# A change to a kernel

A Trainium2 kernel in raw Bass. Each change is traced through the code before it is run; then its result is given, and at the end why.

## The inputs

From the reference program:

~~~python
D_MODEL = 1024
BATCH = 1
SEQ = 2048
DEPTH = 1
EPS = 1e-6
HEAD_DIM = 64
GLA_HEADS = 4
GLA_DK = 48
GLA_DV = 96
GLA_WIDTH = GLA_HEADS * GLA_DV
GLA_GATE_RANK = 16
GLA_GATE_TEMP = 16.0
GLA_CHUNK = 64
LRU_WIDTH = 256
LRU_BLOCKS = 8
LRU_BLOCK = LRU_WIDTH // LRU_BLOCKS
LRU_C = 8.0
LRU_CONV = 4
SWA_HEADS = 6
SWA_WIDTH = SWA_HEADS * HEAD_DIM
DILATED_PATTERNS = ((128, 1), (512, 4), (2048, 16))
SWA_BLOCK = 128
ROPE_THETA = 500000.0
ROPE_DIM = HEAD_DIM // 4
MIX_WIDTH = GLA_WIDTH + LRU_WIDTH + SWA_WIDTH
FFN_DIM = 2816
FFN_CONV = 3
IN_SPLITS = (GLA_HEADS * GLA_DK, GLA_HEADS * GLA_DK, GLA_WIDTH, GLA_WIDTH, GLA_GATE_RANK,
             LRU_WIDTH, LRU_WIDTH, SWA_WIDTH, SWA_WIDTH, SWA_WIDTH)
IN_COLS = sum(IN_SPLITS)
kernel_name = 'hymba_style_gla_rglru_dilated_swa_trunk'
_drawn_inputs = setup_inputs
def setup_inputs(seed: int = 0) -> dict:
    key = jax.random.key(seed)
    ks = jax.random.split(key, 22)
    a0 = jax.random.uniform(ks[12], (DEPTH, LRU_WIDTH), jnp.float32, minval=0.9, maxval=0.999)
    a_base = a0 ** (1.0 / LRU_C)
    lru_lambda = jnp.log(a_base) - jnp.log1p(-a_base)
    return {
        'x': jax.random.normal(ks[0], (BATCH, SEQ, D_MODEL), jnp.float32),
        'norm_mix': _gain(ks[1], (DEPTH, D_MODEL)),
        'w_in': _normal(ks[2], (DEPTH, D_MODEL, IN_COLS), D_MODEL ** -0.5),
        'gla_w_gate': _normal(ks[3], (DEPTH, GLA_GATE_RANK, GLA_HEADS * GLA_DK), GLA_GATE_RANK ** -0.5),
        'gla_b_gate': _normal(ks[4], (DEPTH, GLA_HEADS * GLA_DK), 0.1),
        'gla_norm': _gain(ks[5], (DEPTH, GLA_DV)),
        'lru_conv_w': _normal(ks[6], (DEPTH, LRU_CONV, LRU_WIDTH), LRU_CONV ** -0.5),
        'lru_conv_b': _normal(ks[7], (DEPTH, LRU_WIDTH), 0.02),
        'lru_w_a': _normal(ks[8], (DEPTH, LRU_BLOCKS, LRU_BLOCK, LRU_BLOCK), LRU_BLOCK ** -0.5),
        'lru_b_a': _normal(ks[9], (DEPTH, LRU_WIDTH), 0.1),
        'lru_w_x': _normal(ks[10], (DEPTH, LRU_BLOCKS, LRU_BLOCK, LRU_BLOCK), LRU_BLOCK ** -0.5),
        'lru_b_x': _normal(ks[11], (DEPTH, LRU_WIDTH), 0.1),
        'lru_lambda': lru_lambda,
        'lru_norm': _gain(ks[13], (DEPTH, LRU_WIDTH)),
        'swa_norm': _gain(ks[14], (DEPTH, SWA_WIDTH)),
        'w_out': _normal(ks[15], (DEPTH, MIX_WIDTH, D_MODEL), MIX_WIDTH ** -0.5),
        'norm_ffn': _gain(ks[16], (DEPTH, D_MODEL)),
        'ffn_w_up': _normal(ks[17], (DEPTH, D_MODEL, 2 * FFN_DIM), D_MODEL ** -0.5),
        'ffn_conv_w': _normal(ks[18], (DEPTH, FFN_CONV, 2 * FFN_DIM), FFN_CONV ** -0.5),
        'ffn_conv_b': _normal(ks[19], (DEPTH, 2 * FFN_DIM), 0.02),
        'ffn_w_down': _normal(ks[20], (DEPTH, FFN_DIM, D_MODEL), FFN_DIM ** -0.5),
        'norm_final': _gain(ks[21], (D_MODEL,)),
    }
def setup_inputs(seed=0):
    import zlib
    import numpy as np
    out = dict(_drawn_inputs(seed))
    spreads = {}
    factors = {'gla_b_gate': 4.209, 'lru_b_a': 5.98, 'lru_b_x': 4.622, 'ffn_conv_b': 4.633}
    for name, (base, spread) in spreads.items():
        noise = np.random.default_rng([zlib.crc32(name.encode()), seed]).standard_normal(out[name].shape)
        drawn = base * np.exp(spread * noise) if base else spread * noise
        out[name] = __import__('jax').numpy.asarray(drawn.astype(out[name].dtype))
    for name, factor in factors.items():
        out[name] = (out[name] * factor).astype(out[name].dtype)
    return out
~~~

## The kernel

This version passes the check below. Parts that the changes do not touch are left out, as marked.

~~~python
from contextlib import ExitStack
import numpy as np
import concourse.bass as bass
from concourse import mybir
F32 = mybir.dt.float32
F32R = mybir.dt.float32r
BF16 = mybir.dt.bfloat16
ALU = mybir.AluOpType
ACT = mybir.ActivationFunctionType
AX = mybir.AxisListType
P = 128
D = 1024
KT = D // P
S = 2048
NB = 512
BLOCKS = S // NB
# ... lines 17 to 46 left out
def free_semaphores(nc, used):
# ... lines 48 to 62 left out
def mixer_front(nc, x_t, norm_gain, w_tiles, rope, proj_t, gate_w, gate_b, chunk_starts, causal, ident, gla_gain, lr_consts, lr_gate_w, mix_t,
                stored, first_in, qk_first, idb, ident_bf, mask, masks):
    with ExitStack() as ctx:
        used = []
        ctx.callback(free_semaphores, nc, used)
        def sb(name, shape, dt=F32):
            return ctx.enter_context(nc.sbuf_tensor(name, shape, dt))
        def sem(name):
            used.append(nc.alloc_semaphore(name))
            return used[-1]
# ... lines 73 to 79 left out
        rstd = sb("ip_rstd", [P, S])
# ... lines 81 to 141 left out
        consts_ready = sem("ip_consts_ready")
        hi_ready = sem("ip_hi_ready")
        x_ready = sem("ip_x_ready")
        square_ready = sem("ip_square_ready")
        added = sem("ip_added")
# ... lines 147 to 149 left out
        w_loaded = sem("ip_w_loaded")
# ... lines 151 to 154 left out
        product_done = sem("ip_product_done")
# ... lines 156 to 222 left out
        block = ctx.enter_context(nc.Block())
# ... lines 224 to 612 left out
        def _(dve):
# ... lines 614 to 714 left out
            def gl_decays(j):
# ... lines 716 to 726 left out
                dve.tensor_tensor(halves(to_mid[:, :, :]), halves(cum[:, :, :]), mid, ALU.subtract).then_inc(to_mid_ready, 1)
# ... lines 728 to 733 left out
                dve.tensor_tensor(k_end[:, j % 2, :, :], end, cum[:, :, :], ALU.subtract).then_inc(ends_ready, 1)
                border = cum[:, :, 63:64].to_broadcast([P, GP, 64])
                dve.tensor_tensor(qk_border[:, j % 2, :, 0:64], border, cum[:, :, 0:64], ALU.subtract).then_inc(ends_ready, 1)
                dve.tensor_tensor(qk_border[:, j % 2, :, 64:CH], cum[:, :, 64:CH], border, ALU.subtract).then_inc(ends_ready, 1)
# ... lines 738 to 855 left out
        def _(pe):
            pe.wait_ge(consts_ready, 2)
# ... lines 858 to 873 left out
            def project(n, first, last):
# ... lines 875 to 880 left out
                if last == KT:
                    ins.then_inc(product_done, 1)
            def sum_squares(b):
                pe.wait_ge(added, KT * (b + 1))
# ... lines 885 to 1028 left out
def dilated_attention(nc, proj_t, ident, swa_gain, v_scratch, o_scratch, mix_t, w_down, s_t,
                      proj_stored, first_in, qk_first, idb, mask, w_slabs, w_loaded, w_first_loaded, mix_loaded, out_stored, w_raw, mix_in, w_first, mix_fifth, mix_even_hi):
    with ExitStack() as ctx:
        used = []
        ctx.callback(free_semaphores, nc, used)
        def sb(name, shape, dt=F32):
            return ctx.enter_context(nc.sbuf_tensor("at_" + name, shape, dt))
        def sem(name):
            used.append(nc.alloc_semaphore("at_" + name))
            return used[-1]
# ... lines 1039 to 1058 left out
        def bank(name, n=1):
            return ctx.enter_context(nc.psum_tensor("at_" + name, [P, n * NB], F32))
# ... lines 1061 to 1104 left out
        block = ctx.enter_context(nc.Block())
# ... lines 1106 to 1159 left out
        def _(sp):
# ... lines 1161 to 1201 left out
            def store_weights(i):
                sp.wait_ge(w_summed, 4 * (i + 1))
                sp.dma_start(s_t[i], w_sums[:, i % W_RING, :, :]).then_inc(w_stored[i % W_RING], 16)
            def load_first_of_projection():
                for i in range(W_RING):
                    sp.wait_ge(w_stored[i], 16 * len(range(i, KP, W_RING)))
                sp.dma_start(w_raw[:, 0, :, 0:P], w_slabs[0, :, :, 0:P]).then_inc(w_first_loaded, 16)
                for k in range(4):
                    sp.dma_start(mix_in[:, k, :], mix_t[k, :, blk(0)]).then_inc(mix_loaded[k], 16)
                sp.dma_start(w_raw[:, 0, :, P:2 * P], w_slabs[0, :, :, P:2 * P]).then_inc(w_loaded[0], 16)
                sp.dma_start(mix_fifth[:, :], mix_t[4, :, blk(0)]).then_inc(mix_loaded[4], 16)
                sp.dma_start(w_raw[:, 1, :, :], w_slabs[1]).then_inc(w_loaded[1], 16)
            def store_out(b):
                sp.wait_ge(out_ready, 4 * (b + 1))
                sp.dma_start(mix_t[5:8, :, blk(b)].rearrange("g p s -> p g s"), out[:, b % 2, :, :]).then_inc(out_stored[b % 2], 16)
# ... lines 1217 to 1257 left out
        def _(pool):
# ... lines 1259 to 1271 left out
            def log_weights(i):
# ... lines 1273 to 1279 left out
                pool.tensor_tensor(weight[:, i % 2, 1, 0:n, :], low, theirs, ALU.subtract).then_inc(apart, 1)
                pool.tensor_tensor(weight[:, i % 2, 0, 0:n, :], low, mine, ALU.subtract).then_inc(apart, 1)
# ... lines 1282 to 1296 left out
            def sum_weights(i):
# ... lines 1298 to 1302 left out
                pool.tensor_tensor(at[:, 2, :], at[:, 0, :], at[:, 2, :], ALU.subtract).then_inc(w_summed, 1)
                pool.wait_ge(w_summed, 4 * i + 2)
                pool.tensor_tensor(at[:, 0, :], at[:, 3, :], at[:, 0, :], ALU.subtract).then_inc(w_summed, 1)
                pool.wait_ge(w_summed, 4 * i + 3)
                pool.tensor_tensor(at[:, 1, :], at[:, 1, :], at[:, 0, :], ALU.subtract).then_inc(w_summed, 1)
# ... lines 1308 to 1325 left out
        def _(act):
# ... lines 1327 to 1375 left out
            for j in range(TURNS + 5):
# ... lines 1377 to 1394 left out
                if j == TURNS + 1:
                    for k in range(4):
                        act.wait_ge(mix_loaded[k], 16)
                        act.activation(mix_even_hi[:, k, :], mix_in[:, k, :], ACT.Copy)
        @block.vector
        def _(dve):
# ... lines 1401 to 1442 left out
            def take_outputs(i):
# ... lines 1444 to 1448 left out
                if r == 0 and b >= 2:
                    dve.wait_ge(out_stored[b % 2], 16 * (b // 2))
# ... lines 1451 to 1616 left out
PAIRS = FFN // P
OUT_SLABS = KT // 2
HALVES = 2
# ... lines 1620 to 1622 left out
OC = KT // 2
KP = PAIRS // 2
KH = KT // 2
FFN_ORIGIN = 9344
RING_SLOTS = 11
# ... lines 1628 to 1639 stand in the diff
            used.append(nc.alloc_semaphore("op_" + name))
            return used[-1]
        sb("map", [P, 217600 // 4])
        def placed(name, shape, offset, dt=F32):
            return nc.alloc_sbuf_tensor_at("op_" + name, shape, dt, offset=origin + offset)
# ... lines 1645 to 1655 left out
        banks = [ctx.enter_context(nc.psum_tensor(f"op_bank{i}", [P, NB], F32)) for i in range(4)]
        sum_bank = ctx.enter_context(nc.psum_tensor("op_sum_bank", [P, NB], F32))
        consts_ready = sem("consts_ready")
# ... lines 1659 to 1665 left out
        product_done = sem("product_done")
        added = sem("added")
        square_ready = sem("square_ready")
        summed = sem("summed")
        sum_done = sem("sum_done")
        std_ready = sem("std_ready")
        rstd_ready = sem("rstd_ready")
        gain_in = sem("gain_in")
        normed = sem("normed")
# ... lines 1675 to 1682 stand in the diff
        def mix_at(n):
            return mix_fifth[:, :] if n == 4 else mix_in[:, n % RING, :]
        def mix_known(engine, n):
            if n == 4:
                engine.wait_ge(mix_loaded[4], 16)
            else:
                engine.wait_ge(mix_loaded[n % RING], 16 * (n // RING + (0 if n % RING == 0 and n else 1)))
        @block.sync
        def _(sp):
            def load_weights(n):
                sp.wait_ge(w_ready, n - 1)
                sp.dma_start(w_raw[:, n % 2, :, :], w_slabs[n]).then_inc(w_loaded[n % 2], 16)
            def load_mix(b):
                for k in range(0 if b else 5, KT):
                    n = KT * b + k
                    sp.wait_ge(mix_ready, n - RING + 1)
                    if n == 5:
                        for p in range(2):
                            sp.wait_ge(out_stored[p], 16 * BLOCKS // 2)
                    sp.dma_start(mix_at(n), mix_t[k, :, blk(b)]).then_inc(mix_loaded[n % RING], 16)
            def load_x(b):
# ... lines 1704 to 1706 left out
                if b == 2:
                    sp.wait_ge(product_done, 2)
                    sp.wait_ge(mix_ready, 5)
                sp.dma_start(xs[b], x_t[:, :, blk(b)]).then_inc(x_loaded[b % 2], 16)
            def load_first_of_ffn():
                sp.wait_ge(product_done, KT * 3)
                for o in range(7):
                    sp.wait_ge(h_stored[o], 16)
                for o in (B00, T1, T2, B10, T3, T4, B11):
                    if o == T3:
                        sp.wait_ge(x2_stored, 16 * 3)
                        sp.wait_ge(square_ready, KT * 3)
                    if o == B11:
                        sp.wait_ge(mix_ready, KT * BLOCKS)
                    sp.dma_start(h_raw[:, o, :, :], h_t[o]).then_inc(h_in[o], 16)
            def load_first_slabs():
                sp.wait_ge(w_ready, OUT_SLABS)
                for g in range(2):
                    sp.dma_start(slab[:, g, :, :], slabs[g]).then_inc(slab_in[g], 16)
            def store_h(o, at, done, count):
                sp.wait_ge(done, count)
                sp.dma_start(h_t[o], at).then_inc(h_stored[o], 16)
# ... lines 1729 to 1733 left out
            sp.dma_start(gain[:, :], norm_gain).then_inc(gain_in, 16)
            load_mix(1)
            load_x(2)
            for b in range(BLOCKS):
                sp.wait_ge(added, KT * (b + 1))
                sp.dma_start(x2_t[:, :, blk(b)], xs[b]).then_inc(x2_stored, 16)
                if b == 0:
                    load_mix(2)
                if b == 1:
                    store_h(B00, xs[0][:, 0:KH, :], normed, KH)
# ... lines 1744 to 1754 left out
        @block.scalar
        def _(act):
            def second_high():
                act.wait_ge(w_loaded[0], 16)
                act.activation(w_hi[:, :, P:2 * P], w_raw[:, 0, :, P:], ACT.Copy).then_inc(second_hi_ready, 1)
            def weights_high(n):
                act.wait_ge(w_loaded[n % 2], 16 * (n // 2 + 1))
                to = slice(n * 2 * P, (n + 1) * 2 * P if n else P)
                act.activation(w_hi[:, :, to], w_raw[:, n % 2, :, :] if n else w_raw[:, 0, :, 0:P], ACT.Copy).then_inc(w_hi_ready, 1)
            def high(b, ks):
                if b >= 2 and ks[0] == 0:
                    act.wait_ge(product_done, KT * (b - 1))
# ... lines 1767 to 1770 left out
            def square(b):
                for k in range(KT):
                    n = KT * b + k
                    act.wait_ge(added, n + 1)
                    if n >= 2:
                        act.wait_ge(summed, n - 1)
                    act.activation(squares[:, n % 2, :], xs[b][:, k, :], ACT.Square).then_inc(square_ready, 1)
                    if b == BLOCKS - 1 and k == 3:
                        high_first_of_ffn()
            def high_first_of_ffn():
                act.wait_ge(h_in[B00], 16)
                for i in range(KH):
                    act.activation(h_hi[:, i, :], h_raw[:, B00, i, :], ACT.Copy).then_inc(h_hi_ready, 1)
                act.wait_ge(slab_in[0], 16)
                act.activation(slot[:, 0, :], slab[:, 0, 0, :], ACT.Copy).then_inc(h_hi_ready, 1)
            def root(b):
                act.wait_ge(sum_done, b + 1)
                act.activation(rstd[:, blk(b)], sum_bank[:, :], ACT.Ln, bias=eps[:, :], scale=1.0 / D).then_inc(std_ready, 1)
                act.wait_ge(std_ready, b + 1)
                act.activation(rstd[:, blk(b)], rstd[:, blk(b)], ACT.Exp, scale=-0.5).then_inc(rstd_ready, 1)
# ... lines 1791 to 1800 left out
            act.wait_ge(consts_ready, 2)
# ... lines 1802 to 1809 left out
        @block.gpsimd
        def _(pool):
            def sums_of_first_slab():
                pool.wait_ge(slab_in[0], 16)
# ... lines 1814 to 1821 stand in the diff
                    if n == KT * BLOCKS - 4:
                        sums_of_first_slab()
                    pool.wait_ge(square_ready, n + 1)
                    if k:
                        pool.wait_ge(summed, n)
# ... lines 1827 to 1831 left out
                    ins.then_inc(summed, 1)
        @block.vector
        def _(dve):
            dve.memset(ones[:, :], 1.0).then_inc(consts_ready, 1)
            dve.memset(eps[:, :], EPS).then_inc(consts_ready, 1)
            def second_low():
                dve.wait_ge(second_hi_ready, 1)
                at = slice(P, 2 * P)
                dve.tensor_tensor(w_lo[:, :, at], w_raw[:, 0, :, P:], w_hi[:, :, at].bitcast(F32), ALU.subtract).then_inc(second_ready, 1)
            def weights_low(n):
                dve.wait_ge(w_hi_ready, n + 1)
                at = slice(n * 2 * P, (n + 1) * 2 * P if n else P)
                dve.tensor_tensor(w_lo[:, :, at], w_raw[:, n % 2, :, :] if n else w_raw[:, 0, :, 0:P], w_hi[:, :, at].bitcast(F32),
                                  ALU.subtract).then_inc(w_ready, 1)
            def low(b, k):
                n = KT * b + k
                dve.wait_ge(mix_hi_ready, n + 1)
                dve.tensor_tensor(mix_lo[b % 2][:, k, :], mix_at(n), mix_hi[b % 2][:, k, :].bitcast(F32),
                                  ALU.subtract).then_inc(mix_ready, 1)
# ... lines 1851 to 1860 left out
            def norm(b, k):
                if b == 0 and k == 0:
                    dve.wait_ge(gain_in, 16)
                if k == 0:
                    dve.wait_ge(rstd_ready, b + 1)
                    dve.wait_ge(x2_stored, 16 * (b + 1))
                dve.scalar_tensor_tensor(out=xs[b][:, k, :], in0=xs[b][:, k, :], scalar=gain[:, k:k + 1], in1=rstd[:, blk(b)],
                                         op0=ALU.mult, op1=ALU.mult).then_inc(normed, 1)
            def combine(o, k):
                first, second = xs[0], xs[1]
                if o == T1:
                    if k == 0:
                        dve.wait_ge(normed, 2 * KT)
                        dve.wait_ge(h_stored[B00], 16)
                    ins = dve.tensor_tensor(first[:, k, :], second[:, k, :], first[:, k, :], ALU.subtract)
                elif o == T3:
                    dve.wait_ge(t_ready, k + 1)
                    ins = dve.tensor_tensor(second[:, k, :], second[:, KH + k, :], second[:, k, :], ALU.subtract)
                elif o == T2:
# ... lines 1880 to 1882 left out
                    ins = dve.tensor_tensor(second[:, KH + k, :], second[:, KH + k, :], first[:, k, :], ALU.subtract)
                else:
                    if k == 0:
                        dve.wait_ge(h_stored[B10], 16)
                    dve.wait_ge(t_ready, 2 * KH + k + 1)
                    ins = dve.tensor_tensor(first[:, KH + k, :], first[:, KH + k, :], second[:, KH + k, :], ALU.subtract)
                ins.then_inc(t_ready, 1)
# ... lines 1890 to 1898 stand in the diff
                    n = KT * b + m
                    if b + 1 < BLOCKS:
                        low(b + 1, m)
                    dve.wait_ge(product_done, n + 1)
                    at = xs[b][:, m, :]
                    dve.tensor_tensor(at, banks[n % 4][:, :], at, ALU.add).then_inc(added, 1)
# ... lines 1905 to 1912 left out
        @block.tensor
        def _(pe):
            pe.wait_ge(consts_ready, 2)
            def sum_squares(b):
                pe.wait_ge(summed, KT * (b + 1))
# ... lines 1918 to 1920 left out
            for ks in (range(5), range(5, KT)):
                for m in range(2):
# ... lines 1923 to 1930 left out
                    if ks[0]:
                        ins.then_inc(product_done, 1)
            for b in range(BLOCKS):
                if b:
                    pe.wait_ge(mix_ready, KT * (b + 1))
                for m in range(KT):
# ... lines 1937 to 1939 left out
                    if n >= 4:
                        pe.wait_ge(added, n - 3)
# ... lines 1942 to 1945 left out
                    cols = slice(m * P, (m + 1) * P)
                    product(pe, banks[n % 4][:, :],
                            [w_hi[:, k, cols] for k in range(KT)], [w_lo[:, k, cols] for k in range(KT)],
                            [mix_hi[b % 2][:, k, :] for k in range(KT)],
# ... lines 1950 to 1960 stand in the diff
            used.append(nc.alloc_semaphore("ff_" + name))
            return used[-1]
        RING = RING_SLOTS
        SLOT = 2 * KH * P * 4
# ... lines 1965 to 1968 left out
        def placed(name, shape, offset, dt=F32):
            return nc.alloc_sbuf_tensor_at("ff_" + name, shape, dt, offset=origin + offset)
# ... lines 1971 to 1975 left out
        b_hi = [b_hi_first if o == B00 else placed(f"b_hi{o}", [P, KH, NB], (o if o < B00 else o - 1) * TILE, F32R) for o in range(7)]
# ... lines 1977 to 1992 left out
        banks = [ctx.enter_context(nc.psum_tensor(f"ff_bank{i}", [P, NB], F32)) for i in range(8)]
        out_rstd = rstd[:, 0:HALF]
        total = rstd[:, HALF:S]
        consts_in = sem("consts_in")
        gain_in = sem("gain_in")
        consts_ready = sem("consts_ready")
# ... lines 1999 to 2010 left out
        product_done = sem("product_done")
# ... lines 2012 to 2033 left out
        square_ready = sem("square_ready")
        totalled = sem("totalled")
        sum_done = sem("sum_done")
        tail_summed = sem("tail_summed")
        std_ready = sem("std_ready")
# ... lines 2039 to 2045 stand in the diff
        STEPS = len(DOWN) * KP
        RAW_FIVE = 65
        SUM_AT = {"S2": 0, "S4": 1, "S3": 2, "S1": 3}
# ... lines 2049 to 2063 left out
        def slot(half, m):
# ... lines 2065 to 2067 left out
        def raw_at(half, n, i):
            r = raw_number(half, n)
            return raw_ring[slot(half, r)][:, i, :] if r < 3 else spare[:, r - 3, i, :]
        def raw_before(half, n):
            return [m for m in range(n) if raw_number(half, m) == raw_number(half, n)][-1]
        def act_slot(half, n):
            return slot(half, 3 + 2 * (n % 4))
        def weight_slot(half, n):
            return slot(half, 4 + 2 * (n % 4))
# ... lines 2077 to 2096 left out
        NORM = [(B00, B00, 0, 0), (T3, "B01", 0, 1), (B11, B11, 1, 1), (B10, B10, 1, 0)]
        NORM_AT = {B00: 0, "B01": 1, B11: 2, B10: 3}
        T_AT = {T1: 0, T2: 1, T4: 2, T3: 3}
        HI = [B00, T1, T2, B10, T3, T4, B11]
        HI_AT = {o: i for i, o in enumerate(HI)}
        @block.sync
        def _(sp):
            def load_piece(half, i):
                at, _, kappa, b = NORM[i // KH]
                if i == 0:
                    sp.wait_ge(product_done, USES * half)
                sp.dma_start(b_raw[:, at, i % KH, :], x2_t[:, kappa * KH + i % KH, in_half(half, b)]).then_inc(x2_in[i // KH], 16)
            def load_slab(half, g):
# ... lines 2110 to 2115 left out
                sp.dma_start(raw[:, g % 2, :, :], slabs[g]).then_inc(slab_in[g % 2], 16)
            def store_a(half, g):
                sp.wait_ge(gated, PAIRS * half + g + 1)
                sp.dma_start(a_t[g, :, half * HALF:(half + 1) * HALF], y_val[:, :]).then_inc(a_stored, 16)
            def store_t(half, g):
                i, I = g // 2, KP * half + g // 2
                at = slice(half * NB, (half + 1) * NB)
                if g % 2 == 0:
                    sp.wait_ge(t_made, 4 * I + 1)
                    sp.dma_start(t_t[0, i, :, at], t_sum[:, 0, :]).then_inc(t_stored[0], 16)
                else:
                    for t in (1, 2):
                        sp.wait_ge(t_made, 4 * I + 1 + t)
                        sp.dma_start(t_t[t, i, :, at], t_sum[:, t, :]).then_inc(t_stored[t], 16)
                    sp.wait_ge(t_made, 4 * I + 4)
                    sp.dma_start(t_t[3, i, :, at], t_sum[:, 0, :]).then_inc(t_stored[0], 16)
            def load_step(half, n):
# ... lines 2133 to 2138 left out
                else:
                    sp.wait_ge(product_done, USES * half + (146 if n < 3 else USES))
# ... lines 2141 to 2154 left out
            def load_x(half, i):
# ... lines 2156 to 2164 left out
                sp.dma_start(x_of[b][:, k, :], x2_t[:, k, in_half(half, b)]).then_inc(x_in[2 * b + k // OC], 16)
            def store_out(half, b):
                for o in range(0, KT, OC):
                    sp.wait_ge(out_ready, 2 * KT * half + (0 if b else KT) + o + OC)
                    sp.dma_start(out_t[:, o:o + OC, in_half(half, b)], x_of[b][:, o:o + OC, :]).then_inc(out_stored[b], 16)
            sp.dma_start(conv_all[:, :, :, :], conv).then_inc(consts_in, 16)
            sp.dma_start(gain[:, :, :], gains).then_inc(gain_in, 16)
            sp.wait_ge(x2_stored, 16 * BLOCKS)
# ... lines 2173 to 2197 left out
            for b in range(HB):
                sp.wait_ge(out_stored[b], 32 * HALVES)
        @block.gpsimd
        def _(pool):
            def combine_b(o):
                for k in range(KH):
# ... lines 2204 to 2210 left out
                    elif o == T4:
                        pool.wait_ge(normed, 12 + k + 1)
                        pool.wait_ge(t_ready, 4 * T_AT[T2] + k + 1)
                        ins = pool.tensor_tensor(b_raw[:, T4, k, :], b_raw[:, B10, k, :], b_raw[:, T2, k, :], ALU.subtract)
                    else:
                        ins = pool.tensor_tensor(b_raw[:, T3, k, :], b_raw[:, B11, k, :], b_raw[:, T3, k, :], ALU.subtract)
                    ins.then_inc(t_ready, 1)
            def sums_of_slab(half, g):
                G = PAIRS * half + g
                pool.wait_ge(slab_in[g % 2], 16 * (PAIRS // 2 * half + g // 2 + 1))
# ... lines 2221 to 2227 left out
                pool.tensor_tensor(s12[:, 1, :], s12[:, 0, :], raw[:, g % 2, 0, :], ALU.subtract).then_inc(s_ready, 1)
                pool.tensor_tensor(raw[:, g % 2, 2, :], raw[:, g % 2, 0, :], raw[:, g % 2, 2, :], ALU.subtract).then_inc(s_ready, 1)
            def last_sum_of_slab(half, g):
# ... lines 2231 to 2233 left out
                pool.tensor_tensor(raw[:, g % 2, 1, :], raw[:, g % 2, 1, :], s12[:, 1, :], ALU.subtract).then_inc(s_ready, 1)
# ... lines 2235 to 2237 left out
            def set_halo(g, a):
                if g:
                    pool.wait_ge(gate_conv if a else val_conv, 2 * (PAIRS + g))
                else:
                    pool.wait_ge(out_stored[1], 32)
                pool.tensor_copy(u[:, a, 0:TAPS - 1], halo[:, g, a, :]).then_inc(halo_set, 1)
            def sums_of_gated(half, g):
                I = KP * half + g // 2
                pool.wait_ge(gated, PAIRS * half + g + 1)
                if half and g == 0:
                    pool.wait_ge(out_stored[0], 32)
                if g % 2 == 0:
                    if I:
                        pool.wait_ge(t_stored[0], 32 * I)
                    pool.tensor_tensor(t_sum[:, 0, :], y_val[:, blk(1)], y_val[:, blk(0)], ALU.subtract).then_inc(t_made, 1)
                else:
# ... lines 2254 to 2256 left out
                    pool.tensor_tensor(t_sum[:, 1, :], y_val[:, blk(1)], t_sum[:, 0, :], ALU.subtract).then_inc(t_made, 1)
                    pool.wait_ge(t_kept, I + 1)
                    pool.tensor_tensor(t_sum[:, 2, :], y_val[:, blk(1)], t_sum[:, 2, :], ALU.subtract).then_inc(t_made, 1)
                    pool.wait_ge(t_made, 4 * I + 2)
                    pool.wait_ge(t_stored[0], 16 * (2 * I + 1))
                    pool.tensor_tensor(t_sum[:, 0, :], y_val[:, blk(0)], t_sum[:, 1, :], ALU.subtract).then_inc(t_made, 1)
# ... lines 2263 to 2269 left out
            def totals(half, ts):
                for t in ts:
                    n = 4 * OC * half + t
                    b = final(t)[1]
                    pool.wait_ge(square_ready, n + 1)
# ... lines 2275 to 2278 left out
                            pool.wait_ge(normed, 4 * KH)
                        pool.tensor_copy(total[:, blk(b)], squares[:, t % 2, :]).then_inc(totalled, 1)
                    else:
# ... lines 2282 to 2287 stand in the diff
                    last_sum_of_slab(0, 0)
                    sums_of_slab(0, 1)
                for g in range(PAIRS):
# ... lines 2291 to 2321 left out
        @block.scalar
        def _(act):
            def high_b(half, i):
                o, k = HI[i // KH], i % KH
                if half == 0:
                    act.wait_ge(h_in[o], 16)
# ... lines 2328 to 2334 left out
            def high_w(half, m):
# ... lines 2336 to 2339 left out
                else:
                    act.wait_ge(slab_in[g % 2], 16 * (PAIRS // 2 * half + g // 2 + 1))
                if m >= RING:
                    act.wait_ge(product_done, USES * half + m - RING + 1)
                elif half:
                    j = slot(half, m)
# ... lines 2346 to 2349 left out
                act.activation(ring[slot(half, m)][:, 0, :], source(half, m), ACT.Copy).then_inc(w_hi_ready, 1)
            def keep(half, g, i):
                G = PAIRS * half + g
                act.wait_ge(product_done, use_at(half, ("A00", "S2", "S3")[i], g) + 1)
                if G:
                    act.wait_ge(moved, 4 * (G - 1) + (1, 4, 2)[i])
                if half and g == 0:
                    act.wait_ge(out_stored[1], 32)
                act.activation(e[:, i, :], banks[X[g % 2]][:, :], ACT.Copy).then_inc(e_ready[i], 1)
            def tap(half, g, a):
# ... lines 2360 to 2363 left out
                if G == 0 and a == 0:
                    act.wait_ge(x2_stored, 16 * BLOCKS)
                if G and a == 0:
                    act.wait_ge(t_made, t_count(G - 1))
                if G and a == 0 and G % 2:
                    I = G // 2
                    act.wait_ge(gated, G)
                    if half and g == 1:
                        act.wait_ge(out_stored[0], 32)
# ... lines 2373 to 2376 left out
                if half and g == 0:
                    act.wait_ge(totalled, 4 * OC)
                    act.wait_ge(out_stored[a], 32)
# ... lines 2380 to 2384 left out
            def high_step(half, n):
# ... lines 2386 to 2389 left out
                else:
                    act.wait_ge(product_done, USES * half + 148 + 2 * n)
# ... lines 2392 to 2398 left out
            def square(half, t):
# ... lines 2400 to 2406 left out
                act.activation(squares[:, t % 2, :], x_of[b][:, o, :], ACT.Square).then_inc(square_ready, 1)
            def root_of_projection():
                at = rstd[:, (BLOCKS - 1) * NB:]
# ... lines 2410 to 2413 left out
            def root(half, b):
# ... lines 2415 to 2417 left out
                else:
                    act.wait_ge(sum_done, n)
                act.activation(out_rstd[:, blk(b)], banks[SUM[b]][:, :], ACT.Ln, bias=eps[:, :], scale=1.0 / D).then_inc(std_ready, 1)
                act.wait_ge(std_ready, n)
# ... lines 2422 to 2427 stand in the diff
                        high_w(0, i)
                        if i == 6:
                            high_w(0, 7)
                        for k in range(KH):
# ... lines 2432 to 2434 left out
                    act.wait_ge(consts_ready, 2)
# ... lines 2436 to 2497 left out
        @block.vector
        def _(dve):
            dve.memset(ones[:, :], 1.0).then_inc(consts_ready, 1)
            dve.memset(eps[:, :], EPS).then_inc(consts_ready, 1)
            def norm_b(i):
                slot, _, kappa, b = NORM[i // KH]
# ... lines 2504 to 2511 left out
            def low_b(half, i):
# ... lines 2513 to 2517 left out
                dve.tensor_tensor(b_lo[:, o, k, :], b_raw[:, o, k, :], b_hi[o][:, k, :].bitcast(F32), ALU.subtract).then_inc(b_lo_ready, 1)
            def low_w(half, m):
# ... lines 2520 to 2522 left out
                dve.tensor_tensor(ring[at][:, 1, :], source(half, m), ring[at][:, 0, :].bitcast(F32),
                                  ALU.subtract).then_inc(w_lo_ready, 1)
            def move(half, g, q):
                G = PAIRS * half + g
                a, b = ((0, 0), (1, 1), (1, 0), (0, 1))[q]
                dve.wait_ge(product_done, use_at(half, ("A01", "S1", "A11", "S4")[q], g) + 1)
                dve.wait_ge(e_ready[(0, 2, 2, 1)[q]], G + 1)
                if half and g == 0:
                    dve.wait_ge(out_stored[1], 32)
# ... lines 2532 to 2565 left out
            def low_step(half, n):
                N = STEPS * half + n
                for i, to in enumerate((act_slot(half, n), weight_slot(half, n))):
                    dve.wait_ge(d_hi_ready, 2 * N + i + 1)
                    dve.tensor_tensor(ring[to][:, 1, :], raw_at(half, n, i), ring[to][:, 0, :].bitcast(F32),
                                      ALU.subtract).then_inc(d_lo_ready, 1)
# ... lines 2572 to 2589 left out
            for half in range(HALVES):
# ... lines 2591 to 2642 left out
                        low_w(1, m)
                drain(half, 5)
                if half == 0:
                    low_w(1, 8)
# ... lines 2647 to 2653 stand in the diff
                G = PAIRS * half + g
                o, bank, first = {"A00": (B00, X, True), "S1": (T1, Y, True), "S2": (T2, X, False), "A01": (B10, Z, True),
                                  "S3": (T3, X, False), "A11": (T4, X, False), "S4": (B11, Y, False)}[name]
                pe.wait_ge(w_lo_ready, M + 1)
# ... lines 2658 to 2673 left out
                at = slot(half, m)
# ... lines 2675 to 2680 left out
                ins.then_inc(product_done, 1)
# ... lines 2682 to 2699 left out
                                 ring[acts][:, 0, :], ring[acts][:, 1, :], fresh and i == 0, i == KP - 1, not fresh).then_inc(down_done, 1)
            def sum_squares(half, b):
                pe.wait_ge(drained, OC * GROUPS_OF_DRAINS * half + OC * (5 - b) + SUM[b] % OC + 1)
                pe.wait_ge(totalled, 4 * OC * half + OC * (4 - b))
# ... lines 2704 to 2711 stand in the diff
                        sum_squares(0, 0)
                for n in range(STEPS):
                    if n == 70:
                        sum_squares(half, 1)
# ... lines 2716 to 2720 left out
            for i in range(OC):
                pe.wait_ge(square_ready, 7 * OC + i + 1)
# ... lines 2723 to 2729 left out
def program(nc, t, out_t):
# ... lines 2731 to 2733 left out
    mix_t = nc.dram_tensor("mix_t", [KT, P, S], F32, kind="Internal").ap()
    x2_t = nc.dram_tensor("x2_t", [P, KT, S], F32, kind="Internal").ap()
    h_t = nc.dram_tensor("h_t", [7, P, KH, NB], F32, kind="Internal").ap()
    a_t = nc.dram_tensor("a_t", [PAIRS, P, S], F32, kind="Internal").ap()
    s_t = nc.dram_tensor("s_t", [KP, P, 4, OC * P], F32, kind="Internal").ap()
    t_t = nc.dram_tensor("t_t", [4, KP, P, HALVES * NB], F32, kind="Internal").ap()
    across = []
    def ffn_placed(name, shape, offset, dt=F32):
        return nc.alloc_sbuf_tensor_at("ff_" + name, shape, dt, offset=FFN_ORIGIN + offset)
    ffn_places = [ffn_placed("b_raw", [P, 7, KH, NB], AT_B_LO), ffn_placed("b_lo", [P, 7, KH, NB], AT_B_LO, F32R),
# ... lines 2744 to 2747 left out
    def sem(name):
        across.append(nc.alloc_semaphore(name))
        return across[-1]
# ... lines 2751 to 2755 left out
    w_loaded = [sem(f"op_w_loaded{i}") for i in range(2)]
    w_first_loaded = sem("op_w_first_loaded")
    mix_loaded = [sem(f"op_mix_loaded{i}") for i in range(5)]
    out_stored = [sem(f"at_out_stored{i}") for i in range(2)]
    h_in = [sem(f"ff_h_in{o}") for o in range(7)]
    slab_in = [sem(f"ff_slab_in{i}") for i in range(2)]
    x2_stored = sem("op_x2_stored")
    def placed(name, shape, offset, dt=F32):
        return nc.alloc_sbuf_tensor_at("op_" + name, shape, dt, offset=FFN_ORIGIN + offset)
# ... lines 2765 to 2767 left out
    with ExitStack() as ctx:
        ctx.enter_context(nc.sbuf_tensor("pad_to_1k", [P, 224], F32))
        mixer_front(nc, t["x_t"], t["norm_mix"], t["w_in"], t["rope"], proj_t, t["gla_w_gate"], t["gla_b_gate"], t["starts"], t["causal"], t["ident"],
                    t["gla_norm"], t["lru"], t["lru_w"], mix_t,
                    proj_stored, first_in, qk_first, idb, t["ident_bf"].bitcast(BF16), mask, t["masks"].bitcast(BF16))
        dilated_attention(nc, proj_t, t["ident"], t["swa_norm"], v_scratch, o_scratch, mix_t, t["w_down"], s_t,
                          proj_stored, first_in, qk_first, idb, mask,
                          t["w_out"], w_loaded, w_first_loaded, mix_loaded, out_stored, *op_places[0:4], op_places[4][0])
# ... lines 2776 to 2784 stand in the diff
        out[..., h * 64:h * 64 + DK] = w[..., h * DK:(h + 1) * DK]
    return out
def kernel(**inputs):
# ... lines 2788 to 2793 left out
    arrays = {"x_t": flat(a["x"][0].T.reshape(KT, P, S).transpose(1, 0, 2)), "norm_mix": per_channel(a["norm_mix"][0])}
# ... lines 2795 to 2813 left out
    w_out_slabs = a["w_out"][0].reshape(KT, P, OUT_SLABS, 2 * P).transpose(2, 1, 0, 3)
    arrays["w_out"] = flat(w_out_slabs)
    w_up = a["ffn_w_up"][0].reshape(2, KH, P, 2, PAIRS, P).transpose(4, 2, 3, 0, 1, 5)
    arrays["slabs"] = flat(w_up.reshape(PAIRS, P, 4, KH * P))
    arrays["w_down"] = flat(a["ffn_w_down"][0].reshape(PAIRS, P, 2, OC * P).transpose(2, 0, 1, 3))
    conv = np.concatenate([a["ffn_conv_w"][0], a["ffn_conv_b"]])
    arrays["conv"] = flat(conv.reshape(TAPS + 1, 2, PAIRS, P).transpose(3, 2, 1, 0))
    arrays["gains"] = flat(np.stack([per_channel(a["norm_ffn"][0]), per_channel(a["norm_final"])], axis=1))
# ... lines 2822 to 2825 left out
    out_t = nc.dram_tensor("out_t", [P, KT, S], F32, kind="ExternalOutput").ap()
    program(nc, tensors, out_t)
    r = run(nc, [{"in_" + k: v for k, v in arrays.items()}], core_ids=[0])
    return flat(r.results[0]["out_t"].transpose(2, 1, 0).reshape(1, S, D))
~~~

## The check

Each version is built for the chip and then run in the instruction-level simulator with its race detector on. The run must end, and the outputs must be finite and agree with the reference within bounds. A version can fail by a data race, a semaphore race, a deadlock, NaN or inf, wrong values, a read of memory that it has not written, or a refusal by the build. The simulator fills memory that was never written with NaN and refuses most reads of bytes that still belong to an earlier tile.

## Change 1, to the kernel above

~~~diff
--- before.py
+++ after.py
@@ -1628,12 +1628,10 @@
 AT_RING, AT_S, AT_B_HI, AT_RAW, AT_B_LO = 86528, 131584, 135680, 201216, 143872
 OP_SQUARES, OP_TOTAL, OP_MIX_EVEN, OP_W_RAW, OP_MIX_IN = 84480, 88576, 160256, 201216, 193024
 T3, T4, B00, T1, T2, B10, B11 = range(7)
-def output_projection(nc, mix_t, x_t, w_slabs, norm_gain, rstd, x2_t, h_t, origin, w_loaded, mix_loaded, out_stored,
+def output_projection(nc, block, used, mix_t, x_t, w_slabs, norm_gain, rstd, x2_t, h_t, origin, w_loaded, mix_loaded, out_stored,
                       w_raw, mix_in, w_first, mix_fifth, mix_even,
                       x2_stored, h_in, slab_in, slabs, h_raw, h_lo, h_hi, slab, slab_sums, slot, squares, total):
     with ExitStack() as ctx:
-        used = []
-        ctx.callback(free_semaphores, nc, used)
         def sb(name, shape, dt=F32):
             return ctx.enter_context(nc.sbuf_tensor("op_" + name, shape, dt))
         def sem(name):
@@ -1675,8 +1673,8 @@
         t_ready = sem("t_ready")
         slab_summed = sem("slab_summed")
         h_hi_ready = sem("h_hi_ready")
+        first_low_ready = sem("first_low_ready")
         h_stored = [sem(f"h_stored{o}") for o in range(7)]
-        block = ctx.enter_context(nc.Block())
         xs = [x_first[:, :, :], x_second[:, :, :], x_third[:, :, :], x_first[:, :, :]]
         def blk(b):
             return slice(b * NB, (b + 1) * NB)
@@ -1814,8 +1812,8 @@
                 pool.wait_ge(h_in[B00], 16)
                 pool.tensor_tensor(slab_sums[:, 0, :], slab[:, 0, 2, :], slab[:, 0, 3, :], ALU.add).then_inc(slab_summed, 1)
                 pool.wait_ge(slab_summed, 1)
-                pool.tensor_tensor(slab_sums[:, 1, :], slab_sums[:, 0, :], slab[:, 0, 0, :], ALU.subtract)
-                pool.tensor_tensor(slab[:, 0, 2, :], slab[:, 0, 0, :], slab[:, 0, 2, :], ALU.subtract)
+                pool.tensor_tensor(slab_sums[:, 1, :], slab_sums[:, 0, :], slab[:, 0, 0, :], ALU.subtract).then_inc(slab_summed, 1)
+                pool.tensor_tensor(slab[:, 0, 2, :], slab[:, 0, 0, :], slab[:, 0, 2, :], ALU.subtract).then_inc(slab_summed, 1)
             for b in range(BLOCKS):
                 for k in range(KT if b + 1 < BLOCKS else KT - 1):
                     n = KT * b + k
@@ -1890,9 +1888,9 @@
             def low_first_of_ffn():
                 for i in range(KH):
                     dve.wait_ge(h_hi_ready, i + 1)
-                    dve.tensor_tensor(h_lo[:, B00, i, :], h_raw[:, B00, i, :], h_hi[:, i, :].bitcast(F32), ALU.subtract)
+                    dve.tensor_tensor(h_lo[:, B00, i, :], h_raw[:, B00, i, :], h_hi[:, i, :].bitcast(F32), ALU.subtract).then_inc(first_low_ready, 1)
                 dve.wait_ge(h_hi_ready, KH + 1)
-                dve.tensor_tensor(slot[:, 1, :], slab[:, 0, 0, :], slot[:, 0, :].bitcast(F32), ALU.subtract)
+                dve.tensor_tensor(slot[:, 1, :], slab[:, 0, 0, :], slot[:, 0, :].bitcast(F32), ALU.subtract).then_inc(first_low_ready, 1)
             for b in range(BLOCKS):
                 dve.wait_ge(x_loaded[b % 2], 16 * (b // 2 + 1))
                 for m in range(KT):
@@ -1950,11 +1948,10 @@
                             [mix_lo[b % 2][:, k, :] for k in range(KT)], range(KT)).then_inc(product_done, 1)
                     if b and m == 0:
                         sum_squares(b - 1)
-def conv_ffn(nc, x2_t, h_t, slabs, w_down, conv, gains, rstd, a_t, s_t, t_t, out_t, origin, x2_stored, h_in, slab_in,
+        return product_done, added, first_low_ready, slab_summed
+def conv_ffn(nc, block, used, op_product_done, op_added, op_first_low_ready, op_slab_summed, x2_t, h_t, slabs, w_down, conv, gains, rstd, a_t, s_t, t_t, out_t, origin, x2_stored, h_in, slab_in,
              b_raw, b_lo, b_hi_first, raw, s12, ring_first, op_squares, op_total):
     with ExitStack() as ctx:
-        used = []
-        ctx.callback(free_semaphores, nc, used)
         def sb(name, shape, dt=F32):
             return ctx.enter_context(nc.sbuf_tensor("ff_" + name, shape, dt))
         def sem(name):
@@ -2039,7 +2036,6 @@
         rstd_ready = sem("rstd_ready")
         out_ready = sem("out_ready")
         out_stored = [sem(f"out_stored{b}") for b in range(HB)]
-        block = ctx.enter_context(nc.Block())
         X, Y, Z, SUM = (0, 5), (1, 6), (2, 7), (4, 3)
         DOWN = [("A11", "B11", 0, True), ("A12", "B21", 0, False), ("S2", "T2", 1, True), ("S1", "T1", 0, True),
                 ("S3", "T3", 1, False), ("S4", "B22", 0, False), ("A22", "T4", 1, False)]
@@ -2282,6 +2278,7 @@
                         pool.wait_ge(totalled, n)
                         pool.tensor_tensor(total[:, blk(b)], total[:, blk(b)], squares[:, t % 2, :], ALU.add).then_inc(totalled, 1)
             pool.sem_inc(s_ready, 3)
+            pool.wait_ge(op_product_done, KT * BLOCKS)
             pool.memset(u[:, :, 0:TAPS - 1], 0.0).then_inc(halo_zeroed, 1)
             for half in range(HALVES):
                 if half == 0:
@@ -2422,6 +2419,8 @@
                 act.activation(out_rstd[:, blk(b)], out_rstd[:, blk(b)], ACT.Exp, scale=-0.5).then_inc(rstd_ready, 1)
             for half in range(HALVES):
                 if half == 0:
+                    act.wait_ge(op_product_done, KT * BLOCKS)
+                    act.wait_ge(op_slab_summed, 3)
                     act.sem_inc(b_hi_ready, KH)
                     act.sem_inc(w_hi_ready, 1)
                     for i in range(1, 7):
@@ -2647,7 +2646,6 @@
                 scale_out(half, 0, range(KT))
         @block.tensor
         def _(pe):
-            pe.wait_ge(consts_ready, 2)
             def multiply(half, m):
                 name, g = ORDER[m]
                 M = USES * half + m
@@ -2704,8 +2702,14 @@
                 pe.matmul(banks[SUM[b]][:, :], ones[:, :], total[:, blk(b)], start=True, stop=True).then_inc(sum_done, 1)
             for half in range(HALVES):
                 for m in range(USES):
+                    if half == 0 and m == 0:
+                        pe.wait_ge(op_first_low_ready, KH + 1)
+                    if half == 0 and m < 2:
+                        pe.wait_ge(op_added, KT * BLOCKS - 3 + m)
                     multiply(half, m)
                     if half == 0 and m == 0:
+                        pe.wait_ge(consts_ready, 2)
+                        pe.wait_ge(op_added, KT * BLOCKS)
                         pe.matmul(banks[3][:, :], ones[:, :], op_total[:, 1, :], start=True, stop=False)
                         pe.matmul(banks[3][:, :], ones[:, :], op_squares[:, 1, :], start=False, stop=True).then_inc(op_sum_done, 1)
                     if half and m == 2:
@@ -2776,9 +2780,10 @@
     with ExitStack() as ctx:
         ctx.callback(free_semaphores, nc, across)
         rstd = ctx.enter_context(nc.sbuf_tensor("ffn_rstd", [P, S], F32))
-        output_projection(nc, mix_t, t["x_t"], t["w_out"], t["gains"][:, 0, :], rstd, x2_t, h_t, FFN_ORIGIN, w_loaded, mix_loaded, out_stored,
+        block = ctx.enter_context(nc.Block())
+        taken_over = output_projection(nc, block, across, mix_t, t["x_t"], t["w_out"], t["gains"][:, 0, :], rstd, x2_t, h_t, FFN_ORIGIN, w_loaded, mix_loaded, out_stored,
                           *op_places, x2_stored, h_in, slab_in, t["slabs"], *ffn_places)
-        conv_ffn(nc, x2_t, h_t, t["slabs"], t["w_down"], t["conv"], t["gains"], rstd, a_t, s_t, t_t, out_t, FFN_ORIGIN, x2_stored, h_in, slab_in, *ffn_places)
+        conv_ffn(nc, block, across, *taken_over, x2_t, h_t, t["slabs"], t["w_down"], t["conv"], t["gains"], rstd, a_t, s_t, t_t, out_t, FFN_ORIGIN, x2_stored, h_in, slab_in, *ffn_places)
 def pad_heads(w):
     out = np.zeros(w.shape[:-1] + (GP * P,), np.float32)
     for h in range(GH):
~~~

### Trace

**Step 1, the hunks.**
1. `output_projection` receives `block` and `used`; its own `free_semaphores` callback goes.
2. New semaphore `first_low_ready`; the projection's own `nc.Block()` goes.
3. GpSimd `sums_of_first_slab`: the two later subtractions now raise `slab_summed`, total 3.
4. Vector `low_first_of_ffn`: four subtractions plus one raise `first_low_ready`, total `KH + 1` = 5.
5. The projection returns `product_done, added, first_low_ready, slab_summed`. `conv_ffn` takes them with `block, used`.
6. `conv_ffn` loses its own Block.
7. GpSimd waits for `op_product_done` 32 before the memset of `u`.
8. Scalar waits for `op_product_done` 32 and `op_slab_summed` 3.
9. TensorE: `consts_ready` moves down; `op_first_low_ready` 5 and `op_added` 29, 30 and 32 are new. The reads of `op_total[:, 1, :]` and `op_squares[:, 1, :]` are unchanged.
10. `program` opens one Block for both phases.

The boundary between two Blocks is gone, so in this version the orderings between engines that it gave must come from semaphore waits.

**Step 2, do the new targets have enough increments?** `added` receives one increment per (b, m), in all 4 * 8 = 32. The targets are 29, 30 and 32. `product_done` also ends at 32: the first two products increment in the split first pass and the rest in the loop, as the existing `product_done, n + 1` for n = 31 needs. `slab_summed` is 1 + 1 + 1 = 3. `first_low_ready` is 4 + 1 = 5. The internal wait `slab_summed >= 1` can only be met by the first addition, because the other two instructions follow it. No starved wait appears. The projection code on each engine precedes the FFN code, and no printed wait in the projection asks for an FFN increment.

**Step 3, are the PSUM banks handed over?** The projection uses `banks[n % 4]` and one sum bank. Last users: n = 28 in bank 0, n = 29 in bank 1, n = 30 in bank 2, n = 31 in bank 3. The FFN's m = 0 is A00 into `X[0]` = bank 0, after `added >= 29`, which is raised by the drain of n = 28. Then comes `added >= 32` before the matmul into `banks[3]`, whose last reader raised 32. By then m = 1, S1 into bank 1, is covered too, and bank 2 as well. If the allocator gives the same numbering, all five banks line up; the sum bank, number 4, is read by `root(2)` and is written by the FFN only in its `sum_squares` for b = 0, much later. PSUM closes.

**Step 4, operands of the first product.** `h_lo` and `slot[:, 1, :]` come from Vector, and `first_low_ready >= 5` covers all five. `h_hi` and `slot[:, 0, :]` come from Scalar, and Vector waited for `h_hi_ready` 1..5 before its own increments, so the TensorE wait covers them through Vector. Closed.

**Step 5, who writes slab sums before Scalar reads them?** `pool.sem_inc(s_ready, 3)` is a sequencer increment and by itself proves no completion. Scalar's `act.wait_ge(op_slab_summed, 3)` supplies that. GpSimd itself later reads `s12[:, 1, :]` in `last_sum_of_slab(0, 0)`. The sums were issued at n = 28, and the loop then waits for `summed` up to 30, raised by younger instructions. The Trainium skill calls the GpSimd queue strict FIFO, and this elementwise work keeps each core on its own partitions. No fault is visible here.

**Step 6, new constants.** Vector's FFN memset of `ones` follows its own last drain, which waited for `product_done` 32. TensorE's last use of the old `ones`, `sum_squares(2)` at b = 3, m = 0, was issued before that product, and matmuls complete in order. The old `eps` is read by Scalar in `root(2)`; its call position is left out, so this place stays open. The memset of `u` waits for all 32 products.

**Step 7, who orders the last column sum?** After m = 0 TensorE does:
`pe.wait_ge(consts_ready, 2)`
`pe.wait_ge(op_added, KT * BLOCKS)`
then the matmuls over `op_total[:, 1, :]` and `op_squares[:, 1, :]`.

Writers: for b = 3, k = 7, n = 31, Scalar executes `act.wait_ge(added, n + 1)`, that is `added >= 32`, and only then writes `squares[:, 1, :]` and raises the projection's `square_ready` to 32. GpSimd handles k up to 6 in the last block (`KT - 1`), n = 30: it waits for `square_ready >= 31` and adds into the total, raising `summed` to 31.

So TensorE's `added >= 32` is the very condition that lets the square start. Both engines can be released by the same increment. TensorE needs `square_ready >= 32` and `summed >= 31`, yet neither semaphore is in the returned tuple.

**Step 8, does another wait supply it indirectly?** `consts_ready` comes from Vector memsets. The printed end of Vector's projection work depends on `product_done`, not on squares. `first_low_ready` depends on `h_hi_ready`; Scalar raises those inside `square(3)` at k = 3, that is after the square of n = 27, so squares 28 to 31 come later. The `added` chain depends on TensorE products, and the last block's products are not held by its own squares: `sum_squares(2)` waits for `summed >= 24`. `pe.wait_ge(w_lo_ready, M + 1)` at M = 0 is a Vector semaphore for a slab already prepared. Scalar's `sem_inc(b_hi_ready, KH)` comes after its squares in program order, but it is a sequencer action and no completion signal, and no printed TensorE wait reads it. Lines 2658 to 2673 and 1905 to 1912 are left out; nothing printed there can be credited.

Formerly the end of the projection's Block put all squares and sums before this read. Now the read has no edge from either writer.

**Step 9, remaining hand-overs.** Sync's FFN part waits for `x2_stored, 16 * BLOCKS` before its later loads; its two constant loads come earlier, and their addresses are not fully shown. `squares[:, 1, :]` at 84480 + 2048 = 86528 is also where the ring begins, and the ring's guard lies in left-out lines, so this adds no finding. Scalar's first ring writes follow its own squares and the waits for 32 products.

**Step 10, weighing.** Counts, banks and first-product operands close. The unguarded place is TensorE's reads of `op_squares[:, 1, :]` against Scalar's square n = 31, and of `op_total[:, 1, :]` against GpSimd's sum n = 30. The absent order exists on every schedule, whereas stale values would need TensorE to run early. The expected first report is a data race on these SBUF bytes; only a wait in an unseen line could save the version.

Verdict before the run: it fails with a data race (chance of passing: 22 in 100).

### Result

The version failed with a data race.

~~~text
RaceCondition: Single-core race (core 0)
READ(ff_op_total_56) without proper synchronization with prior op WRITE(ff_op_total_56) which is Pool instruction #352, but this READ is only synchronized with Pool instructions through #344.
Prior Instruction I-12002 :  PL TensorTensor wait:S[op_summed]>=30 out=[dt.float32@ff_op_total_56_set+512:[[1024, 128], [1, 512]]] in=[dt.float32@ff_op_total_56_set+512:[[1024, 128], [1, 512]], dt.float32@ff_op_squares_55_set:[[1024, 128], [1, 512]]] op=AluOpType.add  update:S[op_summed]++1
Current Instruction I-20807 :  PE Matmult wait:S[op_added]>=32 out=[dt.float32@ff_bank3_set:[[512, 128], [1, 512]]] in=[dt.float32@ff_op_total_56_set+512:[[1024, 128], [1, 512]], dt.float32@ff_ones_set:[[128, 128], [1, 128]]] start_tensor_calc=True stop_tensor_calc=False tile_size=(128, 128) tile_position=(0, 0) 
~~~

## Trying a fix

Step 7 found this: TensorE's `op_added` >= 32 leaves Pool instruction #352, the sum n = 30 that waits for `op_summed` >= 30, unordered against the read of `op_total`. Scalar's FFN writes lack the same printed edge to that sum. The repair waits for `summed` 31 and `square_ready` 32.

~~~diff
--- before.py
+++ after.py
@@ -1949,6 +1949,6 @@
                     if b and m == 0:
                         sum_squares(b - 1)
-        return product_done, added, first_low_ready, slab_summed
-def conv_ffn(nc, block, used, op_product_done, op_added, op_first_low_ready, op_slab_summed, x2_t, h_t, slabs, w_down, conv, gains, rstd, a_t, s_t, t_t, out_t, origin, x2_stored, h_in, slab_in,
+        return product_done, added, first_low_ready, slab_summed, square_ready, summed
+def conv_ffn(nc, block, used, op_product_done, op_added, op_first_low_ready, op_slab_summed, op_square_ready, op_summed, x2_t, h_t, slabs, w_down, conv, gains, rstd, a_t, s_t, t_t, out_t, origin, x2_stored, h_in, slab_in,
              b_raw, b_lo, b_hi_first, raw, s12, ring_first, op_squares, op_total):
     with ExitStack() as ctx:
@@ -2422,4 +2422,5 @@
                     act.wait_ge(op_product_done, KT * BLOCKS)
                     act.wait_ge(op_slab_summed, 3)
+                    act.wait_ge(op_summed, KT * BLOCKS - 1)
                     act.sem_inc(b_hi_ready, KH)
                     act.sem_inc(w_hi_ready, 1)
@@ -2711,4 +2712,6 @@
                         pe.wait_ge(consts_ready, 2)
                         pe.wait_ge(op_added, KT * BLOCKS)
+                        pe.wait_ge(op_square_ready, KT * BLOCKS)
+                        pe.wait_ge(op_summed, KT * BLOCKS - 1)
                         pe.matmul(banks[3][:, :], ones[:, :], op_total[:, 1, :], start=True, stop=False)
                         pe.matmul(banks[3][:, :], ones[:, :], op_squares[:, 1, :], start=False, stop=True).then_inc(op_sum_done, 1)
~~~

Both targets are exact totals: 32 squares, and 8 + 8 + 8 + 7 = 31 sums. TensorE then reads after both writers, and Scalar's FFN writes follow GpSimd's last use of the squares and totals. All awaited increments precede the FFN code on their engines, so no deadlock is expected. The main risk is a second race that the first report hid, likely over a constant or a reused SBUF place in left-out lines. Chance of passing: 66 in 100.

The patched version passed the check.

The pass confirms that the two TensorE waits order the column sum behind its writers; the patched version was not run on a chip. The patch cures the fault. Scalar's wait for `op_summed` 31 was not tested alone and rests on a guess about left-out ring guards, so it may be more order than needed. It gives up the overlap of Scalar's first FFN writes with GpSimd's last sum.

## Why change 1 failed

Within one Block, a reader on one engine is ordered after a writer on another only by something from which the writer's completion follows, such as its own completion increment; an increment that merely releases the writer gives no order. The Trainium skill's overview says that engines synchronise only through semaphores, and the code shows which ones. Before the change the end of the projection's Block protected these unchanged matmuls. A chip lacks the order too: stale sums are possible there, depending on timing.

The trace in hindsight. Step 7 decided it: it named both writers and the needed values 31 and 32, which the patched version uses. Step 8 closed the indirect paths. One remark in step 3 does not fit the printed code: it says that the FFN writes bank 4 only in `sum_squares` for b = 0, yet that function first waits for `drained` with the index `SUM[b] % OC`, which points to earlier products in that bank. They likely come much later too, and the verdict does not rest on it.

The unordered `op_squares` read of step 7 is not in the message; the patched version orders it as well. The pass settles, for the checker and for the patched version, the doubts left open in steps 6 and 9: the old `eps`, Sync's two constant loads and the ring beside `squares`. Since Scalar also waits for `op_summed` there, the pass alone does not show whether the left-out ring guard would have sufficed. The split first products in step 2 and the bank numbering in step 3 rested on left-out lines or a guess as well.

To carry over. When two Blocks are merged into one, list every buffer that the second phase reads from or writes over the first. Check that each such access is ordered, directly or through a chain, after the completion of the first phase's writes to it and, where it writes, of the first phase's reads as well; here the `added` count that merely lets Scalar's last square start gave no such order.
